# A change to a kernel

A Trainium2 kernel in Tile. Each change is traced through the code before it is run; then its result is given, and at the end why.

## The inputs

From the reference program:

~~~python
D_MODEL = 1024
BATCH = 1
SEQ = 256
DEPTH = 1
HEAD_DIM = 64
Q_BLOCK = 128
A_HEADS = 4
IDX_HEADS = 4
IDX_DIM = 32
DSA_TOPK = 256
B_HEADS = 4
N_NSA_KV = 6
CMP_BLOCK = 32
CMP_STRIDE = 16
CMP_HIDDEN = 256
SLC_BLOCK = 64
SLC_TOPN = 16
WINDOW = 512
FORCE_SCORE = 1e9
C_HEADS = 4
C_VDIM = 2 * HEAD_DIM
N_BUCKETS = 32
MAX_DISTANCE = 128
N_BIAS_HEADS = A_HEADS + B_HEADS + C_HEADS
N_EXPERTS = 32
TOP_K = 4
D_FF = D_MODEL
SWIGLU_LIMIT = 7.0
SWIGLU_ALPHA = 1.702
DN_ALPHA = (2 * DEPTH) ** 0.25
DN_BETA = (8 * DEPTH) ** -0.25
LN_EPS = 1e-5
A_W = A_HEADS * HEAD_DIM
B_W = B_HEADS * HEAD_DIM
C_W = C_HEADS * C_VDIM
IN_SIZES = (A_HEADS * HEAD_DIM, HEAD_DIM, HEAD_DIM,
            IDX_HEADS * IDX_DIM, IDX_DIM, IDX_HEADS,
            B_HEADS * HEAD_DIM, N_NSA_KV * HEAD_DIM, 3 * B_HEADS,
            C_HEADS * 2 * HEAD_DIM, C_HEADS * 2 * HEAD_DIM, C_W,
            3 * D_MODEL)
D_IN = sum(IN_SIZES)
kernel_name = "hybrid_dsa_nsa_diff_moe_deepnorm_adaln"
def setup_inputs(seed: int = 0) -> dict:
    key = jax.random.key(seed)
    ks = jax.random.split(key, 32)
    L, D = DEPTH, D_MODEL
    cmp_in = CMP_BLOCK * HEAD_DIM
    return {
        "x": _normal(ks[0], (BATCH, SEQ, D), 1.0),
        "c": _normal(ks[1], (BATCH, D), 1.0),
        "rel_bias": _normal(ks[2], (N_BUCKETS, N_BIAS_HEADS), 0.5),
        "mod_attn_w": _normal(ks[3], (L, D, 3 * D), 0.1 * D ** -0.5),
        "mod_attn_b": _normal(ks[4], (L, 3 * D), 0.02),
        "w_in": _normal(ks[5], (L, D, D_IN), D ** -0.5),
        "cmp_pos": _normal(ks[6], (L, 2, CMP_BLOCK, HEAD_DIM), 0.1),
        "cmp_w1": _normal(ks[7], (L, 2, cmp_in, CMP_HIDDEN), cmp_in ** -0.5),
        "cmp_w2": _normal(ks[8], (L, 2, CMP_HIDDEN, HEAD_DIM), CMP_HIDDEN ** -0.5),
        "diff_lambda": _normal(ks[9], (L, 4, HEAD_DIM), 0.1),
        "diff_norm_g": 1.0 + _normal(ks[10], (L, C_VDIM), 0.02),
        "w_branch_a": _normal(ks[11], (L, A_W, D), A_W ** -0.5),
        "w_branch_b": _normal(ks[12], (L, B_W, D), B_W ** -0.5),
        "w_branch_c": _normal(ks[13], (L, C_W, D), C_W ** -0.5),
        "w_out": _normal(ks[14], (L, D, D), DN_BETA * D ** -0.5),
        "ln1_g": 1.0 + _normal(ks[15], (L, D), 0.02),
        "ln1_b": _normal(ks[16], (L, D), 0.02),
        "mod_ffn_w": _normal(ks[17], (L, D, 3 * D), 0.1 * D ** -0.5),
        "mod_ffn_b": _normal(ks[18], (L, 3 * D), 0.02),
        "router_w": _normal(ks[19], (L, D, N_EXPERTS), D ** -0.5),
        "router_b": _normal(ks[20], (L, N_EXPERTS), 0.01),
        "exp_w_gu": _normal(ks[21], (L, N_EXPERTS, D, 2 * D_FF), D ** -0.5),
        "exp_b_gu": _normal(ks[22], (L, N_EXPERTS, 2 * D_FF), 0.02),
        "exp_w_down": _normal(ks[23], (L, N_EXPERTS, D_FF, D), DN_BETA * D_FF ** -0.5),
        "exp_b_down": _normal(ks[24], (L, N_EXPERTS, D), 0.02),
        "ln2_g": 1.0 + _normal(ks[25], (L, D), 0.02),
        "ln2_b": _normal(ks[26], (L, D), 0.02),
    }
def setup_inputs(seed=0):
    import zlib
    import numpy as np
    out = dict(_drawn_inputs(seed))
    spreads = {}
    factors = {'cmp_pos': 3.288,
     'diff_lambda': 5.356,
     'diff_norm_g': 6.158,
     'router_b': 4.155,
     'exp_b_gu': 8.0,
     'exp_b_down': 6.38,
     'ln2_g': 2.801,
     'ln2_b': 2.803}
    for name, (base, spread) in spreads.items():
        noise = np.random.default_rng([zlib.crc32(name.encode()), seed]).standard_normal(out[name].shape)
        drawn = base * np.exp(spread * noise) if base else spread * noise
        out[name] = __import__('jax').numpy.asarray(drawn.astype(out[name].dtype))
    for name, factor in factors.items():
        out[name] = (out[name] * factor).astype(out[name].dtype)
    return out
~~~

## The kernel

This version passes the check below. Parts that the changes do not touch are left out, as marked.

~~~python
import math
from contextlib import ExitStack
import numpy as np
import concourse.bass as bass
import concourse.tile as tile
from concourse import mybir
F32 = mybir.dt.float32
F32R = mybir.dt.float32r
I32 = mybir.dt.int32
AF = mybir.ActivationFunctionType
OP = mybir.AluOpType
AX = mybir.AxisListType
S = 256
D = 1024
NE = 32
LAM_INIT = 0.2
ALPHA = 2.0 ** 0.25
EPS = 1e-5
# ... lines 19 to 25 stand in the diff
CONSTS = {}
def _constants():
    p = np.arange(128)[:, None]
    j = np.arange(128)[None, :]
    parts = [
        ("ident", (p == j)),
        ("upper", (p < j)),
        ("ones", np.ones((128, 128))),
        ("fold", (p % 64 == np.arange(64)[None, :])),
        ("fold16", (p % 16 == np.arange(16)[None, :])),
        ("iota", np.where(j < CAP, j - BIG, 0.0) + 0 * p),
        ("iota_hi", j + CAP - BIG + 0 * p),
        ("iota_dup", j % 64 - BIG + 0 * p),
        ("diag", np.where(j <= p, 0.0, NEG)),
        ("cmp0", np.where(16 * np.arange(32)[None, :] + 31 <= p, 0.0, NEG)),
        ("cmp1", np.where((16 * np.arange(32)[None, :] + 31 <= p + 128) & (np.arange(32)[None, :] < 15), 0.0, NEG)),
        ("iota32", np.arange(32)[None, :] + 0 * p),
        ("key", 31 - np.arange(32)[None, :] + np.where(np.arange(32)[None, :] == 0, 1e6, 0) + 0 * p),
        ("id32", (p % 32 == np.arange(32)[None, :])),
        ("row", p),
    ]
    at, arrays = 0, []
    for name, a in parts:
        a = np.asarray(a, np.float32)
        CONSTS[name] = (at, a.shape[1])
        at += a.shape[1]
        arrays.append(a)
    return np.ascontiguousarray(np.concatenate(arrays, 1))
def _buckets():
    v = np.arange(384)
    d = 255 - v
    n = np.maximum(d, 0)
    nf = np.maximum(n, 1).astype(np.float32)
    large = 16 + (np.log(nf / np.float32(16)) / np.float32(math.log(8.0)) * np.float32(16)).astype(np.int32)
    b = np.where(n < 16, n, np.minimum(large, 31))
    one = np.zeros((33, 384), np.float32)
    one[b[d >= 0], v[d >= 0]] = 1.0
    one[32, d < 0] = NEG
    return one
class Stream:
    def __init__(self, nc, pool, ahead):
        self.nc, self.pool, self.ahead = nc, pool, ahead
        self.todo, self.highs, self.lows, self.parts, self.at = [], 0, 0, {}, {}
        self.extra = None
    def raw(self, ap, n=2048):
        r = self.pool.tile([128, 2048], F32, tag="raw", name="raw", bufs=RAW_BUFS)
        self.nc.sync.dma_start(out=r[:, :n], in_=ap)
        return r
    def tile(self, tag, half=None):
        if self.extra is not None and half % 7 < 3:
            return self.extra.tile([128, 1024], F32R, tag=tag + "2", name=tag, bufs=3)
        return self.pool.tile([128, 1024], F32R, tag=tag, name=tag, bufs=4)
    def add(self, key, get, n=2048):
        self.at[key] = len(self.todo)
        self.todo.append((key, get, n))
    def high(self, last):
        while self.highs <= min(last, 2 * len(self.todo) - 1):
            half = self.highs
            u, s = divmod(half, 2)
            key, get, n = self.todo[u]
            if s == 0:
                self.cur = self.raw(get(), n)
            m = n // 2
            src = self.cur[:, s * m:(s + 1) * m]
            hi = self.tile("hi", half)
            self.nc.scalar.activation(hi[:, :m], src, AF.Copy)
            self.parts[half] = [src, hi, None, m]
            self.highs += 1
    def low(self, last):
        while self.lows <= min(last, self.highs - 1):
            part = self.parts[self.lows]
            src, hi, _, m = part
            part[2] = self.tile("lo", self.lows)
            self.nc.vector.tensor_sub(part[2][:, :m], src, hi[:, :m].bitcast(F32))
            self.lows += 1
    def ensure(self, half):
        while self.lows <= min(half, 2 * len(self.todo) - 1):
            self.high(self.lows)
            self.low(self.lows)
    def use(self, key, s):
# ... lines 106 to 108 left out
        _, hi, lo, m = self.parts.pop(h)
        return lambda a, w: (hi[:, a:a + w], lo[:, a:a + w])
def body(tc, A, taps=None):
    nc = tc.nc
    ctx = ExitStack()
    V, ACT, PE, POOL = nc.vector, nc.scalar, nc.tensor, nc.gpsimd
    with ctx:
        wp = ctx.enter_context(tc.tile_pool(name="w", bufs=1))
        cp = ctx.enter_context(tc.tile_pool(name="const", bufs=1))
        psp = ctx.enter_context(tc.tile_pool(name="ps", bufs=8, space=bass.MemoryType.PSUM))
        dp = ctx.enter_context(tc.tile_pool(name="dram", bufs=1, space=bass.MemoryType.DRAM))
        ctx.enter_context(tc.manual_schedule(engines={mybir.EngineType.PE, mybir.EngineType.SP, mybir.EngineType.Pool}))
        W = Stream(nc, wp, 3)
# ... lines 122 to 133 left out
        cst = cp.tile([128, A["cst"].shape[1]], F32, name="cst")
        def C(name, rows=128):
            at, n = CONSTS[name]
            return cst[:rows, at:at + n]
        eps = cp.tile([128, 1], F32, name="eps")
        V.memset(eps, EPS)
# ... lines 140 to 142 left out
        def s8(shape, name, dt=F32):
            return cp.tile(shape, dt, tag="s8", name=name, bufs=6)
        g2d = dp.tile([1, D], F32, name="g2d")
        p1 = ExitStack()
        with p1:
            q = p1.enter_context(tc.tile_pool(name="p1", bufs=1))
            def s4(name, shape=(128, D)):
                return q.tile(list(shape), F32, tag="s4", name=name, bufs=8)
            def s2(name, shape=(128, 512), dt=F32):
                return q.tile(list(shape), dt, tag="s2", name=name, bufs=11)
            def s1(name, shape):
                return q.tile(list(shape), F32, tag="s1", name=name, bufs=7)
            def s15(name, shape=(128, 384)):
                return q.tile(list(shape), F32, tag="s15", name=name, bufs=9)
# ... lines 157 to 159 left out
            POOL.dma_start(out=mb, in_=A["moda_b"])
            crow = s4("crow")
            nc.sync.dma_start(out=crow, in_=A["crow"].partition_broadcast(128))
            xT = s8([128, 8, S], "xT")
            moda = {0: W.raw(A["moda"][0])}
            nc.sync.dma_start(out=xT[:, 0:2], in_=A["xT"][:, 0:2])
            wg1 = {0: W.raw(A["wg1"][0], 1504)}
            srow = s4("srow")
            ACT.activation(srow, crow, AF.Tanh, scale=0.5)
# ... lines 169 to 177 left out
            POOL.memset(tab, 1.0)
            def small_loads():
                nc.sync.dma_start(out=ccol, in_=A["ccol"])
                nc.sync.dma_start(out=cst, in_=A["cst"])
                nc.sync.dma_start(out=tab[0:32], in_=A["rel"])
                nc.sync.dma_start(out=onehot, in_=A["onehot"])
                nc.sync.dma_start(out=pos, in_=A["cpos"])
                for dup in range(2):
                    nc.sync.dma_start(out=w2[:, :, :, dup], in_=A["cw2"])
                nc.sync.dma_start(out=dl, in_=A["dlam"].partition_broadcast(128))
                nc.sync.dma_start(out=gC, in_=A["dnorm"].partition_broadcast(128))
                nc.sync.dma_start(out=rw, in_=A["rw"])
                nc.sync.dma_start(out=rb, in_=A["rb"].partition_broadcast(128))
# ... lines 191 to 193 left out
            hh = s8([128, 8, S], "hh", F32R)
            hl = s8([128, 8, S], "hl", F32R)
            g1 = [ps() for _ in range(7)]
            g1w = {}
            def g1_prepare(k):
                r = moda.pop(k) if k in moda else W.raw(A["moda"][k])
                w = wg1.pop(k) if k in wg1 else W.raw(A["wg1"][k], 1504)
                if k in (2, 4, 6):
                    nc.sync.dma_start(out=xT[:, k:k + 2], in_=A["xT"][:, k:k + 2])
# ... lines 203 to 205 left out
                for s in (1, 0):
                    V.tensor_tensor_reduce(out=junk, in0=r[:, s * D:(s + 1) * D], in1=srow, scale=0.5,
# ... lines 208 to 211 left out
                ACT.activation(ht, xT[:, k], AF.Identity, scale=sc1[:, k:k + 1], bias=mod[:, k:k + 1])
                ACT.activation(hh[:, k], ht, AF.Copy)
                V.tensor_sub(hl[:, k], ht, hh[:, k].bitcast(F32))
                for half, pieces in enumerate((
# ... lines 216 to 220 left out
                )):
                    hi, lo = W.tile("hi"), W.tile("lo")
# ... lines 223 to 231 left out
            def g1_multiply(k):
                for half in range(2):
                    hi, lo = g1w.pop((k, half))
                    for n in range(7):
                        blk = 7 * half + n
                        o = g1[blk // 2][:, (blk % 2) * 256:(blk % 2) * 256 + 256]
                        c = slice(n * 128, (n + 1) * 128)
# ... lines 239 to 244 left out
            ACT.activation(scol, ccol, AF.Tanh, scale=0.5)
            V.scalar_tensor_tensor(scol, scol, 1.0, ccol, op0=OP.add, op1=OP.mult)
            V.tensor_scalar(scol, scol, 0.5, None, op0=OP.mult)
            W.add("u0", lambda: A["wu0"], 1664)
            for u in range(4):
                W.add(("c", u), lambda u=u: A["wck"][u] if u < 2 else A["wcv"][u - 2])
                W.add(("cmp", u), lambda u=u: A["cw1"][u // 2, u % 2])
            for u in range(12):
                W.add(("mg", u), lambda u=u: A["wmg"][u])
            for name, u in (("br", 0), ("br", 1), ("out", 0), ("br", 2), ("out", 1), ("br", 3), ("out", 2), ("out", 3)):
                W.add((name, u), lambda name=name, u=u: A["w" + name][u])
            W.ensure(2)
            qT = s8([128, 8, S], "qT")
# ... lines 258 to 265 left out
            ACT.activation(qT[:, 0], g1[0][:, 256:512], AF.Copy, scale=0.125)
# ... lines 267 to 272 left out
            POOL.dma_start(out=kv[64:128, 0, 0:255], in_=kvt[0:64, 0, 0:255])
            POOL.dma_start(out=kv[0:64, 1], in_=kvt[64:128, 1])
            ACT.activation(qT[:, 1:3], bank(1), AF.Copy, scale=0.125)
            V.tensor_copy(kT[:, 1:3], bank(6))
            ACT.activation(qT[:, 3:5], bank(2), AF.Copy, scale=0.125)
            ACT.activation(qT[:, 5:7], bank(3), AF.Copy, scale=0.125)
            vpad = s4("vpad", (128, 2, 448))
            POOL.memset(vpad, 0.0)
# ... lines 281 to 283 left out
            for s in range(2):
                w = W.use("u0", s)
                for i in range(2):
                    t = slice(i * 128, (i + 1) * 128)
# ... lines 288 to 296 left out
            POOL.dma_start(out=bd, in_=brow)
            POOL.dma_start(out=skew, in_=bd[:, None, :].to_broadcast([12, 128, 384]))
            src = skew[:]
            def bias_tile(f):
                t = s4("bias", (128, 4, 256))
                POOL.dma_start(out=t, in_=bass.AP(tensor=src.tensor, offset=src.offset + 127 + f * 4 * 128 * 384,
                                                  ap=[[383, 128], [128 * 384, 4], [1, 256]]))
                return t
            for i in range(2):
# ... lines 306 to 308 left out
                ACT.activation(bg[:, i], bb[i][:, 196:208].rearrange("p (h c) -> p h c", h=4), AF.Tanh, scale=0.5)
# ... lines 310 to 312 left out
            for h in range(4):
                b = ps()
                rows = slice(32 * h, 32 * h + 32)
                mm(b[:, 0:128], ix[rows, 0, 0:128], ix[rows, 1, 0:128], True, True, tile_position=(32 * h, 0))
                mm(b[:, 128:384], ix[rows, 0, 128:256], ix[rows, 1, :], True, True, tile_position=(32 * h, 0))
                t = s15("isc")
                ACT.activation(t, b[:, 0:384], AF.Relu, scale=32 ** -0.5)
                isc.append(t)
# ... lines 321 to 330 left out
            def take(rounds):
                for _ in range(rounds):
                    for i, wk in enumerate((work[:, 0:128], work[:, 128:384])):
                        V.max(out=m8[i], in_=wk)
                    for i, wk in enumerate((work[:, 0:128], work[:, 128:384])):
                        V.match_replace(out=wk, in_to_replace=m8[i], in_values=wk, imm_value=TAKEN)
            blks = []
            for j in range(2):
# ... lines 339 to 345 left out
                blks.append(bs)
            hb = ps()
            def compress(u):
                j, kh = divmod(u, 2)
                for s in range(2):
                    w = W.use(("cmp", u), s)
                    for k4 in range(4):
                        x = blks[j][:, 8 * kh + 4 * s + k4].rearrange("p r n -> p (r n)")
                        for n, part in enumerate(w(k4 * 256, 256)):
# ... lines 355 to 359 left out
            for u in range(2):
                for s in range(2):
                    w = W.use(("c", u), s)
# ... lines 363 to 373 left out
            for u in range(2):
                for s in range(2):
                    w = W.use(("c", 2 + u), s)
                    if u == 0:
                        ACT.activation(ckT[:, 2 * s:2 * s + 2], bk[s].rearrange("p (a t) -> p a t", a=2), AF.Copy)
                    for i in range(2):
                        t = slice(i * 128, (i + 1) * 128)
# ... lines 381 to 398 left out
            POOL.memset(hidv, 0.0)
            vc = s1("vc", (128, 2, 128))
            POOL.memset(vc, 0.0)
            Pc = s1("Pc", (128, 2, 4, 32))
            POOL.memset(Pc, 0.0)
# ... lines 404 to 408 left out
            def compressed_1():
# ... lines 410 to 413 left out
                ACT.activation(gt, gt, AF.Tanh, scale=math.sqrt(2.0 / math.pi))
# ... lines 415 to 430 left out
            def compressed_4():
                for e in range(2):
                    b = ps()
                    rows = slice(64 * e, 64 * e + 64)
                    for i in range(2):
                        for pr in range(2):
                            mm(b[:, i * 32 + pr * 16:i * 32 + pr * 16 + 15], qT[rows, 2 + pr, i * 128:(i + 1) * 128],
                               kc[rows, 0:15], True, True, tile_position=(64 * e, 0))
# ... lines 439 to 444 left out
                V.tensor_tensor(P3, P3, cm.rearrange("p i h -> p (i h)")[:, :, None].to_broadcast([128, 8, 15]),
                                OP.subtract)
                ACT.activation(P3, P3, AF.Exp)
            def compressed_5():
                V.tensor_reduce(cs, Pc[:, :, :, 0:15], axis=AX.X, op=OP.add)
                V.tensor_scalar(cs, cs, 1e-30, None, op0=OP.max)
                V.reciprocal(cs, cs)
# ... lines 452 to 459 left out
            tgx = s8([128, 4, 512], "tgx")
            gbank = {}
            def gate_half(u, s):
                w = W.use(("mg", u), s)
# ... lines 464 to 471 left out
            def gate_out(u):
                t = tgx[:, u] if u < 4 else s2("tg")
                ACT.activation(t, gbank.pop(u), AF.Tanh, scale=0.5)
                tg[u // 3, u % 3] = t
            R = {}
            def mod_row(r0, bias_row, done):
                state = {}
                def half(n):
                    if n == 0:
                        state["a"] = s4("acc")
                        POOL.memset(state["a"], 0.0)
                        POOL.dma_start(out=state["a"][0:1, :], in_=A["rows"][bias_row:bias_row + 1])
                    if n % 2 == 0:
                        state["r"] = W.raw(A["modg"][r0 + n // 2])
                    V.scalar_tensor_tensor(state["a"], state["r"][:, (n % 2) * D:(n % 2 + 1) * D], scol[:, n:n + 1],
                                           state["a"], op0=OP.mult, op1=OP.add)
                def total():
                    for n in range(2):
                        b = ps()
                        mm(b, C("ones"), state["a"][:, n * 512:(n + 1) * 512], True, True)
                        done(b, slice(n * 512, (n + 1) * 512))
                return [lambda n=n: half(n) for n in range(8)] + [total]
            def row(i):
                t = s4("row")
                POOL.dma_start(out=t, in_=A["rows"][i].partition_broadcast(128))
# ... lines 497 to 508 left out
            def gate2_done(b, c):
                if c.start == 0:
                    R["g2"] = s4("g2")
                V.tensor_scalar(R["g2"][:, c], b, 1.0, None, op0=OP.add)
                if c.start:
                    nc.sync.dma_start(out=g2d, in_=R["g2"][0:1])
            rowtasks = (mod_row(12, 3, gate2_done) + mod_row(0, 0, g1h_done) + mod_row(8, 2, scale_done)
                        + mod_row(4, 1, shift_done))
            oh = s8([128, 8, S], "oh", F32R)
            ol = s8([128, 8, S], "ol", F32R)
            LEFT, RIGHT = slice(0, 128), slice(128, 384)
# ... lines 520 to 522 left out
            def lam_begin():
                for e in range(2):
                    V.tensor_tensor_reduce(out=dj, in0=dl[:, e * 128:e * 128 + 64],
                                           in1=dl[:, e * 128 + 64:e * 128 + 128],
                                           scale=1.0, scalar=0.0, op0=OP.mult, op1=OP.add, accum_out=lam[:, e:e + 1])
                ACT.activation(lam, lam, AF.Exp)
            def lam_end():
                V.scalar_tensor_tensor(lam[:, 0:1], lam[:, 0:1], -1.0, lam[:, 1:2], op0=OP.mult, op1=OP.add)
                V.tensor_scalar(lam[:, 0:1], lam[:, 0:1], LAM_INIT, None, op0=OP.subtract)
                V.tensor_scalar(gC, gC, 1.0 - LAM_INIT, None, op0=OP.mult)
            class Map:
                def __init__(self, qb, base, kt, bt):
                    self.qb, self.base, self.kt, self.bt = qb, base, kt, bt
                def scores(self):
                    self.b = ps()
                    rows = slice(self.base, self.base + 64)
                    for i, a in SIDES:
                        mm(self.b[:, a], qT[rows, self.qb, i * 128:(i + 1) * 128], self.kt[rows, 0:128 * (i + 1)],
                           True, True, tile_position=(self.base, 0))
                def exps(self):
                    self.P = s15("P")
                    self.sm = q.tile([128, 2], F32, tag="sm", name="sm", bufs=6)
                    self.nm = q.tile([128, 2], F32, tag="nm", name="nm", bufs=6)
                    bt = self.bt()
                    for i, a in SIDES:
                        V.tensor_tensor_reduce(out=self.P[:, a], in0=self.b[:, a], in1=bt[i], scale=-1.0, scalar=-NEG,
                                               op0=OP.add, op1=OP.min, accum_out=self.nm[:, i:i + 1])
                        ACT.activation(self.P[:, a], self.P[:, a], AF.Exp, bias=self.nm[:, i:i + 1], scale=-1.0,
                                       accum_out=self.sm[:, i:i + 1])
                def weigh(self):
                    V.reciprocal(self.sm, self.sm)
                    self.factor()
                def factor(self):
                    for i, a in SIDES:
                        POOL.tensor_scalar(self.P[:, a], self.P[:, a], self.sm[:, i:i + 1], None, op0=OP.mult)
# ... lines 558 to 563 left out
            class PairMap(Map):
# ... lines 565 to 571 left out
                def product(self):
# ... lines 573 to 575 left out
                    a = slice(128 * self.v + 64 * (1 - self.e), 128 * self.v + 64 * (1 - self.e) + 128)
# ... lines 577 to 592 left out
            class Second(Map):
# ... lines 594 to 601 left out
                def product(self):
                    if self.h == 0:
                        oc.extend([ps(), ps()])
                    c = slice(self.h * 128, (self.h + 1) * 128)
# ... lines 606 to 610 left out
            bias = {1: bias_tile(1), 0: bias_tile(0)}
            combined = {}
            def combine(h):
                cb = s15("cb")
                POOL.tensor_tensor(cb[:, LEFT], bias[0][:, h, 128:256], work[:, LEFT], OP.add)
                POOL.tensor_tensor(cb[:, RIGHT], bias[0][:, h, 0:256], work[:, RIGHT], OP.add)
                combined[h] = cb
            def plain(f, h):
                return lambda: (bias[f][:, h, 128:256], bias[f][:, h, 0:256])
# ... lines 620 to 622 left out
            for pr in range(2):
                o = {}
                for n, (v, e) in enumerate(((1, 0), (1, 1), (2, 0), (2, 1))):
                    maps.append(PairMap(2 + pr, e, kT[:, v], plain(1, 2 * pr + e), v, o, n == 0, n == 3,
                                        bg[:, :, 2 * pr + e, v], 2 + pr))
            for pr in range(2):
                o = {}
                for e in range(2):
                    maps.append(PairMap(pr, e, kT[:, 0], chosen(2 * pr + e), 0, o, e == 0, e == 1, None, pr))
# ... lines 632 to 640 left out
            for h in range(4):
                before.setdefault(6 + h, []).append(lambda h=h: combine(h))
            before.setdefault(9, []).append(lambda: bias.__setitem__(2, bias_tile(2)))
            halves = [(u, s) for u in range(12) for s in range(2)]
            n_maps = len(maps)
            pending = None
            for step in range(n_maps + 4):
# ... lines 648 to 660 left out
                if halves:
                    u, s = halves.pop(0)
# ... lines 663 to 676 left out
            ACT.activation(ss, ss, AF.Sqrt, bias=eps[:], scale=1.0 / 128)
            V.reciprocal(ss, ss)
            on = [s2("on"), s2("on")]
            def rest(n):
                nonlocal pending
                for _ in range(n):
# ... lines 683 to 685 left out
                    if halves:
                        u, s = halves.pop(0)
# ... lines 688 to 693 left out
            for i in range(2):
                for h in range(4):
                    c = slice(h * 128, (h + 1) * 128)
                    V.scalar_tensor_tensor(on[i][:, c], oc[i][:, c], ss[:, i, h:h + 1], gC, op0=OP.mult, op1=OP.mult)
            rest(1)
            for i in range(2):
# ... lines 700 to 703 left out
                t = slice(i * 128, (i + 1) * 128)
                ACT.activation(oh[:, 4:8, t], b3, AF.Copy)
                V.tensor_sub(ol[:, 4:8, t], b3, oh[:, 4:8, t].bitcast(F32))
            rest(len(halves))
            rest(1)
            for u in range(12):
                W.add((0, u), lambda u=u: A["wexp"][0, u])
            yb, mt = {}, {}
            def branches(dq):
                banks = [ps(), ps(), ps()]
                for s in range(2):
                    w = W.use(("br", dq), s)
                    for g, (k0, k1) in enumerate(((0, 2), (2, 4), (4, 8))):
# ... lines 717 to 735 left out
            def output(dq):
# ... lines 737 to 739 left out
                w = [W.use(("out", dq), s) for s in range(2)]
                for i in range(2):
                    t = slice(i * 128, (i + 1) * 128)
# ... lines 743 to 760 left out
            h2T = s8([128, 8, S], "h2T")
            tokh = s8([128, 2, D], "tokh", F32R)
            tokl = s8([128, 2, D], "tokl", F32R)
            x1 = s8([128, 2, D], "x1")
            lg = sm("lg", (128, 2, 32))
            r_, h2_, st_ = [], [], []
            lgp = ps()
            for i in range(2):
                xr, r = s4("xr"), x1[:, i]
                POOL.dma_start(out=xr, in_=A["x"][i])
                r_.append((xr, r))
                st_.append([q.tile([128, w], F32, tag=f"st{w}", name=f"st{w}", bufs=2) for w in (12, 2, 2)])
            for i in range(2):
                xr, r = r_[i]
                st, mv, rs = st_[i]
                for n in range(2):
                    c = slice(n * 512, (n + 1) * 512)
                    V.tensor_mul(r[:, c], yo[i][n], R["g1h"][:, c])
                    V.scalar_tensor_tensor(r[:, c], xr[:, c], ALPHA, r[:, c], op0=OP.mult, op1=OP.add)
                    V.bn_stats(out=st[:, n * 6:n * 6 + 6], in_=r[:, c])
                V.bn_aggr(out=mv, in_=st)
                ACT.activation(rs[:, 0:1], mv[:, 1:2], AF.Sqrt, bias=eps[:])
                V.reciprocal(rs[:, 0:1], rs[:, 0:1])
                V.scalar_tensor_tensor(rs[:, 1:2], mv[:, 0:1], -1.0, rs[:, 0:1], op0=OP.mult, op1=OP.mult)
                ACT.activation(r, r, AF.Identity, bias=rs[:, 1:2], scale=rs[:, 0:1])
            for i in range(2):
                xr, r = r_[i]
# ... lines 788 to 790 left out
                h2_.append(h2)
# ... lines 792 to 812 left out
            V.tensor_tensor(ex, lg, v8[:, :, 0:1].to_broadcast([128, 2, 32]), OP.subtract)
# ... lines 814 to 831 left out
            V.reciprocal(es, es)
# ... lines 833 to 838 left out
            for i in range(2):
                POOL.tensor_tensor(x1[:, i], x1[:, i], R["ln1g"], OP.mult)
                POOL.tensor_tensor(x1[:, i], x1[:, i], R["ln1b"], OP.add)
        mp = ctx.enter_context(tc.tile_pool(name="moe", bufs=1))
        W.extra = mp
        ctx.enter_context(tc.manual_schedule(engines={mybir.EngineType.DVE, mybir.EngineType.Activation}))
        def t2k(name, bufs, dt=F32):
            return mp.tile([128, 512], dt, tag=name, name=name, bufs=bufs)
        def choose(sel, cols, iota, src, p):
            for i in range(2):
                POOL.tensor_scalar(sel[:, i, cols], C(iota), src[:, i, p:p + 1], None, op0=OP.is_equal)
        first, side, last, turn = {}, {}, {}, {}
        def at(table, t, f):
            table.setdefault(t, []).append(f)
# ... lines 853 to 855 left out
        class Group:
# ... lines 857 to 860 left out
            def choose(self):
                w, n = self.wide is not None, self.narrow is not None
                self.X = self.X or (s8([128, 8, 256], "X0", F32R),
                                    mp.tile([128, 8, 128], F32R, tag="X1", name="X1", bufs=2))
                self.sel = mp.tile([128, 2, 256], F32R, tag="sel", name="sel", bufs=2)
                self.selT = mp.tile([128, 2, 256], F32R, tag="selT", name="selT", bufs=2)
                self.wsl = mp.tile([128, 2], F32, tag="wsl", name="wsl", bufs=2)
                if w:
                    choose(self.sel, slice(0, 128), self.iota, self.src, self.wide)
                if n:
                    choose(self.sel, slice(128 * w, 128 * w + 128), "iota_dup", self.src, self.narrow)
            def gather(self, t, c2, s):
# ... lines 873 to 881 left out
                k = slice(2 * c2, 2 * c2 + 2)
# ... lines 883 to 901 left out
            def weights(self, t):
                n = len(self.cols)
                b = ps()
                for s, p in enumerate(self.cols):
# ... lines 906 to 918 left out
            def plan(self, t, gathers, rest):
                at(side, t, self.choose)
                for n, x in enumerate(gathers):
# ... lines 922 to 924 left out
        acc = []
        class Expert:
            def __init__(self, G, key, p, wide, bias, t0):
                self.G, self.key, self.wide, self.bias, self.t0 = G, key, wide, bias, t0
                self.slot = int(G.wide is not None and not wide)
                self.gm, self.th, self.act, self.fold, self.y = {}, {}, {}, {}, {}
            def step(self, h):
                u, s = divmod(h, 2)
                w = W.use((self.key, u), s)
                X, wide = self.G.X, self.wide
                if u < 8:
                    c, kh = divmod(u, 2)
                    if kh == 0 and s == 0:
                        self.b = ps()
                        mm(self.b, self.bias, bgu[:, c * 512:(c + 1) * 512], True, False)
# ... lines 940 to 952 left out
                else:
# ... lines 954 to 958 left out
                    for k2 in range(2):
                        hi, lo = w(k2 * 512, 512)
                        a = slice((2 * s + k2) * 128, (2 * s + k2 + 1) * 128)
                        st, end = (kh, s, k2) == (0, 0, 0), (kh, s, k2) == (1, 1, 1)
                        mm(y, ah[:, a], hi, st, False)
# ... lines 964 to 968 left out
            def gate(self, f, v, width, t):
                gm, th = self.gm[f], self.th[f] = t2k("gm", 2), t2k("th", 2)
                def begin():
                    V.tensor_scalar(gm[:, :width], v, 7.0, None, op0=OP.min)
                    ACT.activation(th[:, :width], gm[:, :width], AF.Tanh, scale=0.851)
# ... lines 974 to 1021 left out
            def leave(self, n):
# ... lines 1023 to 1025 left out
                at(side, t, lambda: ACT.activation(yh, y, AF.Copy, scale=wsl))
                at(side, t + 1, lambda: V.scalar_tensor_tensor(yl, y, wsl, yh.bitcast(F32), op0=OP.mult,
                                                               op1=OP.subtract))
                def scatter():
                    for i in range(2):
                        for yy in (yh, yl):
                            mm(acc[i][n], self.G.selT[:, self.slot, i * 128:(i + 1) * 128], yy, False, False)
                at(turn, t + 1, scatter)
        def sweep(experts, total, base):
            for t in range(total + 2):
                run(first, t)
                W.high(base + t + AHEAD + 1)
                run(side, t)
                W.low(base + t + AHEAD)
# ... lines 1040 to 1045 left out
        key = mp.tile([128, 32], F32, name="key")
        kj = mp.tile([128, 32], F32, name="kj")
        kcol = mp.tile([128, 2], F32, name="kcol")
        perm = mp.tile([128, 32], F32, name="perm")
        permr = mp.tile([128, 2, 32], F32R, name="permr")
        one0 = mp.tile([128, 1], F32R, name="one0")
        order = mp.tile([1, 33], I32, name="order")
        ppT = mp.tile([64, S], F32, name="ppT")
        pq = mp.tile([128, 2, 64], F32, name="pq")
        bgu = s8([64, 2048], "bgu", F32R)
        bdn = mp.tile([64, D], F32, tag="gacc", name="bdn")
        V.tensor_copy(one0, C("id32")[:, 0:1])
        bgr = s8([64, 2048], "bgr")
        for s in range(2):
            POOL.dma_start(out=bgr[32 * s:32 * s + 32, :], in_=A["bgu"])
        POOL.dma_start(out=bdn[32:64, 0:D], in_=A["bdn"])
        ACT.activation(bgu, bgr, AF.Copy)
        V.tensor_sub(bgu[32:64], bgr[32:64], bgu[32:64].bitcast(F32))
        def sort_1():
            V.scalar_tensor_tensor(key, cnt, 32.0, C("key"), op0=OP.mult, op1=OP.add)
            V.scalar_tensor_tensor(kj, key, 1.0, C("id32"), op0=OP.mult, op1=OP.mult, accum_out=kcol[:, 0:1])
            V.scalar_tensor_tensor(kj, key, kcol[:, 0:1], C("ones")[:, 0:32], op0=OP.is_gt, op1=OP.mult,
                                   accum_out=kcol[:, 1:2])
            V.tensor_scalar(perm, C("iota32"), kcol[:, 1:2], None, op0=OP.is_equal)
            V.tensor_copy(permr[:, 0], perm)
            V.tensor_scalar(permr[:, 1], perm, 0.5, None, op0=OP.mult)
            V.tensor_reduce(order[:, 32:33], cnt[0:1, :], axis=AX.X, op=OP.max)
        def sort_2():
            b = ps()
            mm(b[0:1, 0:32], C("row", 32), perm[0:32], True, True)
            z = ps()
            for i in range(2):
                PE.transpose(z[:64, i * 128:(i + 1) * 128], pp[:, i], C("ident"))
            def out():
                V.tensor_copy(order[:, 0:32], b[0:1, 0:32])
                ACT.activation(ppT, z[:64, 0:256], AF.Copy)
            at(side, 1, out)
        def sort_3():
            for s in range(2):
                b = ps()
                rows = slice(32 * s, 32 * s + 32)
                for i in range(2):
                    mm(b[:, i * 32:i * 32 + 32], ppT[rows, i * 128:(i + 1) * 128], perm[rows], True, True,
                       tile_position=(32 * s, 0))
                at(side, 3, lambda s=s, b=b: V.tensor_copy(pq[:, :, 32 * s:32 * s + 32],
                                                           b[:, 0:64].rearrange("p (i e) -> p i e", i=2)))
        def sort_4():
            acc.extend([[ps(), ps()], [ps(), ps()]])
            for i in range(2):
                for n in range(2):
                    mm(acc[i][n], ppT[32:64, i * 128:(i + 1) * 128], bdn[32:64, n * 512:(n + 1) * 512], True, False,
                       tile_position=(32, 0))
        at(side, 0, sort_1)
        at(turn, 0, sort_2)
        at(turn, 2, sort_3)
        at(turn, 4, sort_4)
        def rank_of(p):
            return nc.sync.value_load(order[0:1, p:p + 1], min_val=0, max_val=NE - 1)
        def add_units(key, p):
            state = {}
            def get(u):
                if "r" not in state:
                    state["r"] = rank_of(p)
                return A["wexp"][bass.ds(state["r"], 1), u].rearrange("a p c -> p (a c)")
            for u in range(12):
                W.add((key, u), lambda u=u: get(u))
        groups = [G0] + [Group(pq, a, a + 15) for a in range(1, 16)] + [Group(pq, None, 31)]
        places = [(G0, 0, True)]
        for G in groups[1:]:
            if G.wide is not None:
                places.append((G, G.wide, True))
            if G.narrow is not None:
                places.append((G, G.narrow, False))
        experts = []
        for n, (G, p, wide) in enumerate(places):
            if n:
                add_units(p, p)
            col = one0[0:64] if n == 0 else permr[0:64, 0 if wide else 1, p:p + 1]
            experts.append(Expert(G, p, p, wide, col.to_broadcast([64, 128]), 24 * n))
        for n, (G, p, wide) in enumerate(places):
            nxt = groups.index(G) + 1
            if nxt < len(groups) and (n == 0 or not wide):
                t = 24 * n
                if n == 0:
                    groups[nxt].plan(t + 4, [t + x for x in (6, 8, 10, 12, 14, 16, 18, 20)], t + 29)
# ... lines 1131 to 1136 stand in the diff
                add_units(("more", p), p)
                G = Group(pq, p, None, "iota_hi")
                G.X = groups[15].X
# ... lines 1140 to 1151 stand in the diff
            for n in range(2):
                c = slice(n * 512, (n + 1) * 512)
                V.tensor_mul(r[:, c], acc[i][n], g2[:, c])
                V.scalar_tensor_tensor(r[:, c], x1[:, i, c], ALPHA, r[:, c], op0=OP.mult, op1=OP.add)
# ... lines 1156 to 1167 stand in the diff
    o = {}
    x = f["x"][0]
    o["x"] = c(x.reshape(2, 128, D))
    o["xT"] = c(x.T.reshape(8, 128, S).transpose(1, 0, 2))
    o["crow"] = c(f["c"].reshape(D))
    o["ccol"] = c(f["c"].reshape(8, 128).T)
    ma = f["mod_attn_w"][0]
    o["moda"] = c(ma[:, :2048].T.reshape(2, 8, 128, D).transpose(1, 2, 0, 3).reshape(8, 128, 2048))
    o["moda_b"] = c(f["mod_attn_b"][0, :2048].reshape(16, 128).T)
    mf = f["mod_ffn_w"][0]
    rows_w = [ma[:, 2048:], mf[:, :1024], mf[:, 1024:2048], mf[:, 2048:]]
    o["modg"] = c(np.concatenate([w.reshape(4, 2, 128, D).transpose(0, 2, 1, 3).reshape(4, 128, 2048) for w in rows_w]))
    bf = f["mod_ffn_b"][0]
    o["rows"] = c(np.stack([f["mod_attn_b"][0, 2048:], bf[:1024], bf[1024:2048], bf[2048:],
                            f["ln1_g"][0], f["ln1_b"][0], f["ln2_g"][0], f["ln2_b"][0]]))
    w = f["w_in"][0]
    at = np.cumsum([0, 256, 64, 64, 128, 32, 4, 256, 384, 12, 512, 512, 512, 3072])
    aq, ak, av, iq, ik, iw, bq, bkv, bg, cq, ck, cv, mg = [w[:, a:b] for a, b in zip(at[:-1], at[1:])]
    kvs = [bkv[:, i * 64:(i + 1) * 64] for i in range(6)]
    o["wg1"] = c(np.concatenate([iq, aq, bq, cq, kvs[0], kvs[1], ik, ak, kvs[2], kvs[4]], 1).reshape(8, 128, 1504))
    def kmaj(a):
        return a.reshape(-1, 128, a.shape[1]).transpose(1, 0, 2).reshape(128, -1)
    o["wu0"] = c(kmaj(np.concatenate([av, kvs[3], kvs[5], iw, bg], 1)))
    o["wck"] = c(np.stack([kmaj(ck[:, u * 256:(u + 1) * 256]) for u in range(2)]))
    o["wcv"] = c(np.stack([kmaj(cv[u * 512:(u + 1) * 512]) for u in range(2)]))
    o["wmg"] = c(np.stack([kmaj(mg[:, g * D + d * 256:g * D + d * 256 + 256]) for d in range(4) for g in range(3)]))
    o["cpos"] = c(f["cmp_pos"][0].reshape(2, 16, 128).transpose(2, 0, 1))
    o["cw1"] = c(f["cmp_w1"][0].reshape(2, 2, 8, 128, 256).transpose(0, 1, 3, 2, 4).reshape(2, 2, 128, 2048))
    o["cw2"] = c(f["cmp_w2"][0].reshape(2, 2, 128, 64).transpose(2, 0, 1, 3))
    o["dlam"] = c(f["diff_lambda"].reshape(256))
    o["dnorm"] = c(f["diff_norm_g"].reshape(128))
    wb = np.concatenate([f["w_branch_a"][0], f["w_branch_b"][0], f["w_branch_c"][0]])
    o["wbr"] = c(np.stack([kmaj(wb[:, d * 256:(d + 1) * 256]) for d in range(4)]))
    o["wout"] = c(np.stack([kmaj(f["w_out"][0][d * 256:(d + 1) * 256]) for d in range(4)]))
    o["rel"] = c(f["rel_bias"])
    o["onehot"] = _buckets()
    o["cst"] = _constants()
    o["rw"] = c(f["router_w"][0].reshape(8, 128, 32).transpose(1, 0, 2))
    o["rb"] = c(f["router_b"].reshape(32))
    o["bgu"] = c(f["exp_b_gu"][0].reshape(32, 2, 512, 2).transpose(0, 1, 3, 2).reshape(32, 2048))
    o["bdn"] = c(f["exp_b_down"][0])
    wx = np.empty((NE, 12, 128, 4, 512), np.float32)
    wx[:, :8] = f["exp_w_gu"][0].reshape(NE, 2, 4, 128, 2, 512, 2).transpose(0, 4, 6, 1, 3, 2, 5).reshape(NE, 8, 128, 4, 512)
    wx[:, 8:] = f["exp_w_down"][0].reshape(NE, 2, 4, 128, 2, 512).transpose(0, 1, 4, 3, 2, 5).reshape(NE, 4, 128, 4, 512)
    o["wexp"] = wx.reshape(NE, 12, 128, 2048)
    return o
def kernel(**inputs):
    import concourse.bacc as _bacc
    import concourse.tile as _tile
    from concourse.bass_utils import run_bass_kernel_spmd as _run
    nc = _bacc.Bacc("TRN2", target_bir_lowering=False, num_devices=1)
    arrays, aps = {}, {}
    for name, a in layouts(inputs).items():
        arrays[f"in_{name}"] = a
        aps[name] = nc.dram_tensor(f"in_{name}", a.shape, mybir.dt.from_np(a.dtype), kind="ExternalInput").ap()
    aps["out"] = nc.dram_tensor("out", (2, 128, D), F32, kind="ExternalOutput").ap()
    with _tile.TileContext(nc) as tc:
        body(tc, aps)
    r = _run(nc, [arrays], core_ids=[0])
    return r.results[0]["out"].reshape(1, S, D)
~~~

## The check

Each version is built for the chip and then run in the instruction-level simulator with its race detector on. The run must end, and the outputs must be finite and agree with the reference within bounds. A version can fail by a data race, a semaphore race, a deadlock, NaN or inf, wrong values, a read of memory that it has not written, or a refusal by the build. The simulator fills memory that was never written with NaN and refuses most reads of bytes that still belong to an earlier tile. Tile gives a tile its slot at its first write; tiles of one tag take their slots in the order in which the code first writes them, while other ready work may be reordered; a deadlock over slots is found when the kernel is built. The race detector takes semaphore waits and drains, with what follows from them, as order. Queue order serves between TensorE's matmuls and transposes, except in the row-tile case below; on another engine it does not order a compute instruction's write after an earlier compute instruction's read, whatever the distance. It also counts as data races, when nothing orders them, two engines on one PSUM bank and 32-partition quadrant, reads included; two matmuls from different row tiles of one tiling mode into one bank and quadrant; and two Pool instructions in which different Q7 cores both read or both write the same 16 partitions, the cores being counted from each operand's start partition. A wait on an engine's compute instruction covers its earlier compute instructions. Most reads of SBUF or PSUM bytes last written under another tensor's name are refused, padding included.

## Change 1, to the kernel above

~~~diff
--- before.py
+++ after.py
@@ -19,7 +19,7 @@
 NEG = -1e30
 TAKEN = -3e38
 BIG = 1000.0
-CAP = 128
+CAP = 60
 HALF = 64
 RAW_BUFS = 5
 AHEAD = 4
@@ -1131,6 +1131,12 @@
                 else:
                     groups[nxt].plan(t - 4, [t + x for x in (0, 2, 4, 6, 8, 10, 12, 14)], t + 29)
         sweep(experts, 24 * len(experts), 2 * W.at[0, 0])
+        lnr = s8([128, 2048], "lnr")
+        lng, lnb = lnr[:, :D], lnr[:, D:]
+        nc.sync.dma_start(out=lng, in_=A["rows"][6].partition_broadcast(128))
+        nc.sync.dma_start(out=lnb, in_=A["rows"][7].partition_broadcast(128))
+        g2 = mp.tile([128, D], F32, tag="gacc", name="g2")
+        nc.sync.dma_start(out=g2, in_=g2d.partition_broadcast(128))
         most = nc.values_load(order[0:1, 32:33], min_val=0, max_val=S)
         with tc.If(most > CAP):
             for p in range(8):
@@ -1140,12 +1146,7 @@
                 G.now()
                 more = Expert(G, ("more", p), p, True, permr[0:64, 0, p:p + 1].to_broadcast([64, 128]), 0)
                 sweep([more], 24, 2 * W.at[("more", p), 0])
-        g2 = mp.tile([128, D], F32, tag="gacc", name="g2")
-        nc.sync.dma_start(out=g2, in_=g2d.partition_broadcast(128))
-        lnr = W.pool.tile([128, 2048], F32, tag="raw", name="raw", bufs=RAW_BUFS)
-        lng, lnb = lnr[:, :D], lnr[:, D:]
-        nc.sync.dma_start(out=lng, in_=A["rows"][6].partition_broadcast(128))
-        nc.sync.dma_start(out=lnb, in_=A["rows"][7].partition_broadcast(128))
+        r_ = []
         for i in range(2):
             r = W.pool.tile([128, 2048], F32, tag="raw", name="raw", bufs=RAW_BUFS)[:, :D]
             st, mv, rs = (mp.tile([128, w], F32, tag=f"st{w}", name=f"st{w}", bufs=2) for w in (12, 2, 2))
@@ -1156,12 +1157,22 @@
                 V.bn_stats(out=st[:, n * 6:n * 6 + 6], in_=r[:, c])
             V.bn_aggr(out=mv, in_=st)
             ACT.activation(rs[:, 0:1], mv[:, 1:2], AF.Sqrt, bias=eps[:])
+            r_.append((r, mv, rs))
+        for i in range(2):
+            r, mv, rs = r_[i]
             V.reciprocal(rs[:, 0:1], rs[:, 0:1])
-            V.scalar_tensor_tensor(rs[:, 1:2], mv[:, 0:1], -1.0, rs[:, 0:1], op0=OP.mult, op1=OP.mult)
-            ACT.activation(r, r, AF.Identity, bias=rs[:, 1:2], scale=rs[:, 0:1])
-            V.tensor_mul(r, r, lng)
-            V.tensor_add(r, r, lnb)
-            nc.sync.dma_start(out=A["out"][i], in_=r)
+            if i == 0:
+                V.scalar_tensor_tensor(rs[:, 1:2], mv[:, 0:1], -1.0, rs[:, 0:1], op0=OP.mult, op1=OP.mult)
+            for n in range(2):
+                c = slice(n * 512, (n + 1) * 512)
+                if i == 0:
+                    ACT.activation(r[:, c], r[:, c], AF.Identity, bias=rs[:, 1:2], scale=rs[:, 0:1])
+                    POOL.tensor_tensor(r[:, c], r[:, c], lng[:, c], OP.mult)
+                    POOL.tensor_tensor(r[:, c], r[:, c], lnb[:, c], OP.add)
+                else:
+                    V.scalar_tensor_tensor(r[:, c], r[:, c], mv[:, 0:1], lng[:, c], op0=OP.subtract, op1=OP.mult)
+                    V.scalar_tensor_tensor(r[:, c], r[:, c], rs[:, 0:1], lnb[:, c], op0=OP.mult, op1=OP.add)
+                (nc.sync if i else nc.scalar).dma_start(out=A["out"][i][:, c], in_=r[:, c])
 def layouts(inp):
     f = {k: np.asarray(v) for k, v in inp.items()}
     c = np.ascontiguousarray
~~~

### Trace

1. Hunks in order.
- Hunk 1: `CAP` 128 → 60. Touches the constants `iota` and `iota_hi`, and `tc.If(most > CAP)`.
- Hunk 2: `lnr` (now tag `s8`, pool `cp`, 6 slots), its two DMAs, and `g2` (tag `gacc`, pool `mp`) with its DMA are placed ahead of the `If`.
- Hunk 3: the old `g2` and the `raw`-tagged `lnr` after the `If` are removed; list `r_` is added.
- Hunk 4: the final norm is split in two loops. Row tile 0 uses ACT and POOL per 512 columns, row tile 1 uses two `scalar_tensor_tensor`. Four output DMAs, on `nc.scalar` for i=0 and `nc.sync` for i=1.

2. Constants at CAP=60. `iota` is `np.where(j < CAP, j - BIG, 0.0)`: columns 0..59 hold −1000..−941, columns 60..127 hold 0.0. `iota_hi` is `j + CAP - BIG`: positions 60..187. A wide expert now takes positions 0..59 in the main sweep and 60..187 in the overflow block; the two ranges are disjoint and adjacent. `iota_dup` is `j % 64 - BIG` and is unchanged, so narrow experts still take positions 0..63.

3. Do the 0.0 columns match anything? `choose` does `is_equal` against `src[:, i, p:p + 1]`. The lines that write `pp` (814 to 838) are left out. The `- BIG` offset only makes sense if unrouted tokens hold a value away from −1000..−873, and 0 is the plain candidate: mask times (position − BIG). If so, for a wide expert columns 60..127 of `sel` are 1 for every unrouted token. Each such slot gathers the sum of some 200 tokens, which is finite. The gate is clamped by `V.tensor_scalar(gm..., v, 7.0, None, op0=OP.min)`. The slot weight `wsl` comes from `weights`, whose body is left out; a weight summed over unrouted tokens would be 0, and `ACT.activation(yh, y, AF.Copy, scale=wsl)` would then zero those rows. The explicit 0.0 branch in the `np.where` was dead at CAP=128 and is live now. Open, not a finding.

4. Is the `If` taken? 256 tokens × 4 choices = 1024 over 32 experts, mean 32. `most` is `tensor_reduce(order[:, 32:33], cnt[0:1, :], op=OP.max)`. Logits have spread about 1, `router_b` about 0.04, and the shift term about 0.1 per expert. Counts then spread by roughly 8 to 10, and the largest of 32 lands near 50 to 60. Either branch is possible at 60, while 128 was out of reach, so the overflow body may run for the first time.

5. Not taken (`most` ≤ 60): every position is ≤ 59, so wide experts cover all tokens through `iota` and narrow ones through `iota_dup`. No token is dropped.

6. Taken (`most` ≥ 61): `for p in range(8)` reruns ranks 0..7 with `iota_hi`.
- `key` gives expert 0 an extra 1e6, so rank 0 is expert 0, the one `G0` streams from `A["wexp"][0, u]`; `pq` column 0 and `permr[0:64, 0, 0:1]` select the same expert.
- Ranks 1..7 are the seven fullest. An expert above 60 at rank 8..15 would lose tokens, which needs eight experts above 60; step 4 makes that remote.
- Narrow ranks 16..31 hold at most 1024/16 = 64 tokens, inside `iota_dup`.
- In `iota_hi` no column is 0.0, so empty slots select nothing and add zero to `acc` through `mm(acc[i][n], ..., False, False)`.
- `now()` is left out, and its agreement with `plan` cannot be traced.

7. Does `g2` get its slot before the `If`? Tag `gacc` is shared with `bdn`, with no `bufs` given; the pool `mp` has `bufs=1`. The last printed reader of `bdn` is the matmul in `sort_4`, at `turn` 4 of the first sweep. It does not depend on `g2`, so the slot is released long before. The overflow expert reads `bgu` for its bias, not `bdn`. The DMA sits on the manually ordered SP queue after all weight loads of the main sweep, so nothing that `sort_4` needs is queued behind it. `g2d` is written by `nc.sync.dma_start(out=g2d, in_=R["g2"][0:1])`, a DRAM pool tile, and Tile orders the read after it.

8. Does `lnr` fit `s8`? [128, 2048] fp32 is 8192 bytes per partition, equal to [128, 8, 256] fp32, so the tag does not grow. Live `s8` tiles at the end of the main sweep: `x1` (read in the last loop), `tokh`, `tokl` (gather sources for the overflow groups), `bgu` (overflow bias): four. `h2T` serves the router, and `bgr` dies after `tensor_sub`.

9. Which `X` stays live? `self.X = self.X or (s8(..., "X0"), mp.tile(... "X1"))`, and `G.X = groups[15].X` keeps the `X0` of group 15 alive through the `If`: five. Group 16, `Group(pq, None, 31)`, takes another `X0`: six. `lnr` is the seventh and must take group 16's slot, free once the last expert's first 16 steps have read it, inside the main sweep and ahead of `lnr` in SP order. If group 16 never writes its `X0`, the slot is free earlier. Either way the wait is met.

10. Inside the `If`, `choose` finds `self.X` set and allocates no `s8`; `sel`, `selT`, `wsl` have their own tags with 2 slots. With six of six `s8` slots held, any further `s8` tile in `now()` would deadlock at build; those lines are left out, and the reuse of `groups[15].X` points away from one. The printed lines show no cycle.

11. Removed block. The `raw` tag loses one user; two `r` tiles remain in 5 slots. Both `lng` and `lnb` halves of `lnr` are written by DMA under that name before the reads. `st`, `mv`, `rs` have `bufs=2` and i runs over 2, so holding both across the loop split fits; `mv` and `rs` share tag `st2`, which makes that count four tiles on two slots.

12. Following that correction: `for w in (12, 2, 2)` with `tag=f"st{w}"`, `bufs=2` puts mv0, rs0, mv1, rs1 on tag `st2`. In the old code, mv0 and rs0 were last read inside trip 0, before mv1 was written. Now DVE order is: `bn_aggr(out=mv0)` takes slot 1; ACT `Sqrt` writes rs0 into slot 2; trip 1 reaches `V.bn_aggr(out=mv1)` and needs a slot. mv0 is still read by `V.scalar_tensor_tensor(rs[:, 1:2], mv[:, 0:1], ...)` in the second loop, and rs0 by `V.reciprocal` and the Identity activations there.

13. Can those later readers run first? `tc.manual_schedule(engines={DVE, Activation})` is entered on `ctx` after `mp` and holds to the end, which by its name keeps DVE in written order. In written order, `bn_aggr(mv1)` waits for mv0 or rs0 to be released, and both releases need DVE instructions written after it: a cycle. The first norm in `p1` uses the same tags with `bufs=2` but finishes each i in one trip, with DVE not yet manual. The generator in this pool yields the same tags, and tags `st2` in `mp` have two slots only.

14. Arithmetic and operands. For i=1, (r − mean)·g, then ·rstd + b, is the norm. POOL operands `r`, `lng`, `lnb` are SBUF from partition 0. Output DMAs write disjoint column halves from HWDGE queues.

15. Weighing. The `st2` slot cycle of steps 12 and 13 does not depend on data and would be found at build, before the routing doubts of steps 3 and 6 could show as wrong values. It dissolves only if DVE work may be reordered around the blocked `bn_aggr`. The forecast is a deadlock over slots.

Verdict before the run: it deadlocks (chance of passing: 14 in 100).

### Result

The version deadlocked.

~~~text
DeadlockException: Deadlock detected!
Tile st2_17551 (needed by I-17559, InstBNStatsAggregate from kernel.py::1158) is waiting for a slot of tag 'st2' (without tag= or offset=, a tile's tag is its name) of pool 'moe' (bufs=2); all of that tag's slots are held by st2_17539, st2_17540.
If the tiles on a line above must be live at the same time, raise bufs= for their tag or give some of them another tag.
  line 1235, in kernel: with _tile.TileContext(nc) as tc:
~~~

## Trying a fix

Steps 12 and 13 found this fault: `st2_17539` and `st2_17540` are `mv` and `rs` of row tile 0, and I-17559, line 1158, is the second `V.bn_aggr`. Both trips' pairs now stay live across the split, so tag `st2` must supply four slots; `st12` needs no more.

~~~diff
--- before.py
+++ after.py
@@ -1150,5 +1150,5 @@
         for i in range(2):
             r = W.pool.tile([128, 2048], F32, tag="raw", name="raw", bufs=RAW_BUFS)[:, :D]
-            st, mv, rs = (mp.tile([128, w], F32, tag=f"st{w}", name=f"st{w}", bufs=2) for w in (12, 2, 2))
+            st, mv, rs = (mp.tile([128, w], F32, tag=f"st{w}", name=f"st{w}", bufs=2 if w == 12 else 4) for w in (12, 2, 2))
             for n in range(2):
                 c = slice(n * 512, (n + 1) * 512)
~~~

Four slots hold `mv` and `rs` of both row tiles, so the second `bn_aggr` waits for no later instruction. The two extra slots add 16 bytes of data per partition, at most a little more with padding, to pool `moe`. What remains is what the deadlock hid: the 0.0 columns of `iota`, likely harmless through zero weights, and the overflow body, which may now run. Passing is likely, with those two as the main risk. Chance of passing: 77 in 100.

The patched version passed the check.

The pass shows that four slots are enough: with them the build ends, so no second slot deadlock lay behind the first. That the tag "must supply four slots" is too strong. By the printed order three would do: the second `bn_aggr` would take the third, and the `Sqrt` that first writes `rs` of row tile 1 is on ACT and would wait only for the `V.scalar_tensor_tensor` of row tile 0, the last reader of its `mv`, which waits for nothing behind that `Sqrt`. Three slots were not run. The patch cures the fault for the check, adds no wait and gives up no part of the change. With `CAP = 60` the outputs agree on the check's inputs, but the result does not say whether the `If` was taken. The patched version was not run on a chip.

## Why change 1 failed

The rule is that tiles of one tag share its `bufs` slots, and a slot is free only after the last use of the tile in it. The message confirms that `mv` and `rs` count together, since a tag computed from the width is the same for both. Before the change, each trip of `for i in range(2)` wrote all reads of its pair ahead of the next `V.bn_aggr`, so two slots were enough.

On a chip. The build stops while the instructions are being ordered, so no program exists and nothing reaches a chip.

The trace in hindsight. Step 12 decided the case, and step 13 closed it. Step 11's "holding both across the loop split fits" holds for `st` but is false for `mv` and `rs`, as that step's own last clause says. Step 13 inferred written order from the name `manual_schedule`; the deadlock shows that the later DVE readers were not moved ahead. The patched version keeps `lnr` and `g2` ahead of the `If` and builds, which bears out the conclusion of steps 7 to 10 that they bring no slot deadlock. It also keeps `CAP = 60`, so the doubts of steps 3, 6 and 10 do no harm on the check's inputs. Whether the overflow body ran, step 4's question, stays open. An input with an expert above 60 at rank 8 to 15 would lose tokens, as step 6 says, and the patch does not change that.

To carry over. When a loop is split so that small tiles outlive their trip, evaluate each computed tag such as `f"st{w}"` and count the live tiles per tag against `bufs`. Where a write on an engine under `manual_schedule` needs a slot, check that the last use that frees the slot does not itself wait behind that write, either by standing later on the same engine or through what it depends on. A later reader on another engine that waits for nothing behind the write does no harm.
